# A change to a kernel

A Trainium2 kernel in raw Bass. Each change is traced through the code before it is run; then its result is given, and at the end why.

## The inputs

From the reference program:

~~~python
D_MODEL = 1024
BATCH = 1
SEQ = 512
DEPTH = 1
DEC_BATCH = 8
DEC_SEQ = 1
PAST_LEN = 256
PAGE_SIZE = 128
A_HEADS = 4
A_DQK = 64
A_DV = 2 * A_DQK
A_WIDTH = A_HEADS * A_DV
B_HEADS = 4
B_DH = 64
B_WIDTH = B_HEADS * B_DH
DILATED_GROUPS = ((128, 1), (512, 4), (2048, 16))
N_GROUPS = 3
N_MEM = 256
M_HEADS = 4
M_DH = 64
M_WIDTH = M_HEADS * M_DH
N_BRANCH = 3
Q_BLOCK = 128
RMS_EPS = 1e-6
NEG_INF = -1e30
IN_SPLIT_SIZES = (A_HEADS * 2 * A_DQK, A_HEADS * 2 * A_DQK, A_WIDTH, A_WIDTH,
                  N_GROUPS * 3 * B_WIDTH, B_WIDTH, M_WIDTH, M_WIDTH, N_BRANCH * D_MODEL)
IN_WIDTH = sum(IN_SPLIT_SIZES)
IN_SPLIT_POINTS = tuple(int(v) for v in np.cumsum(IN_SPLIT_SIZES)[:-1])
kernel_name = 'hybrid_diffattn_dilated_memory_decode_step'
~~~

The reference program's inputs, by name, type and shape:

~~~text
x_prompt: float32 [1, 512, 1024]
x_sample: float32 [8, 1, 1024]
mem_prompt: float32 [1, 256, 1024]
cache_diff_kv: float32 [1, 20, 128, 2, 4, 128]
page_table: int32 [8, 2]
cache_win1_kv: float32 [1, 8, 128, 2, 4, 64]
cache_win2_kv: float32 [1, 8, 256, 2, 4, 64]
cache_win3_kv: float32 [1, 8, 256, 2, 4, 64]
cache_mem_kv: float32 [1, 8, 256, 2, 4, 64]
g_norm: float32 [1, 1024]
w_in: float32 [1, 1024, 8192]
g_mem: float32 [1, 1024]
w_mem_kv: float32 [1, 1024, 512]
lambda_q1: float32 [1, 64]
lambda_k1: float32 [1, 64]
lambda_q2: float32 [1, 64]
lambda_k2: float32 [1, 64]
g_subln: float32 [1, 128]
w_proj_a: float32 [1, 512, 1024]
w_proj_b: float32 [1, 256, 1024]
w_proj_m: float32 [1, 256, 1024]
w_out: float32 [1, 1024, 1024]
g_final: float32 [1024]
~~~

## The kernel

This version passes the check below. Parts that the changes do not touch are left out, as marked.

~~~python
from contextlib import ExitStack
import numpy as np
import concourse.bass as bass
from concourse import mybir
D = 1024
T = 512
NS = 8
TT = T + NS
HALF = TT // 2
KT = D // 128
NMEM = 256
CW = 256
# ... lines 13 to 15 left out
QT = T // 128
W_A = 2 * 128 + 1
G_ROWS = (128, 64, 16)
DIL = (1, 4, 16)
# ... lines 20 to 32 left out
def build_kernel(nc, ins, outs):
# ... lines 34 to 38 left out
    SEQ = sum(PARTS, [])
    N_A, N_SECOND, N_BM, N_THIRD, N_OUT = (sum(map(len, PARTS[:i])) for i in range(1, 6))
# ... lines 41 to 55 left out
    cache_a = ins["cache_diff_kv"].rearrange("l n p s h d -> (l n) p s (h d)")
    cache_1 = ins["cache_win1_kv"].rearrange("l b p s h d -> (l b) p s (h d)")
    cache_2 = ins["cache_win2_kv"].rearrange("l b (j r) s h d -> (l b) j r s (h d)", r=DIL[1])
    cache_3 = ins["cache_win3_kv"].rearrange("l b (j r) s h d -> (l b) j r s (h d)", r=DIL[2])
    cache_m = ins["cache_mem_kv"].rearrange("l b (t p) s h d -> (l b) p t s (h d)", p=128)
# ... lines 61 to 69 left out
    q_rows = nc.dram_tensor("q_rows", [NS, 1536], f32, kind="Internal").ap()
    ctx = ExitStack()
    early = ExitStack()
    with ctx:
        def sb(name, shape, dt=f32, where=ctx):
            return where.enter_context(nc.sbuf_tensor(name, shape, dt))
        def sem(name):
            return ctx.enter_context(nc.semaphore(name))
# ... lines 78 to 87 left out
        ident = sb("ident_sb", [128, 128])
# ... lines 89 to 93 left out
        lamv = sb("lamv", [128, 8])
        gs = sb("gs", [128, 2])
        prod = sb("prod", [128, 1024], f32, early)
        stage = sb("stage", [128, 2, 512], f32, early)
        q_all = sb("q_all", [128, 2, 512], f32, early)
        early.close()
        sb("below_high", [128, 2 * 2 * TT], f32, early)
        early.close()
        gate = sb("gate", [128, 3, 2, TT])
        g_fin = sb("g_fin", [128, D])
        memh = sb("memh", [128, KT, NMEM], f32r, early)
        meml = sb("meml", [128, KT, NMEM], f32r, early)
        early.close()
        rsq_split = sb("rsq_split", [128, 2, 512], f32r, early)
        early.close()
        work = sb("work", [128, 4 * KT * NMEM // 2], f32, early)
# ... lines 110 to 113 left out
        region = sb("region", [128, 16 * TT], f32, early)
        qah = sb("qah", [128, 4, T], f32r, low)
        kah = sb("kah", [128, 4, T], f32r, low)
        low.close()
        v_b = sb("v_b", [128, 3, QT, 256], f32, early)
        bias_b = sb("bias_b", [128, 4, 518], f32, early)
        vT = sb("vT", [128, 4, TT], f32, early)
        ring = sb("ring", [128, 2, 2, 512], f32, early)
        kmT = sb("kmT", [128, 2, NMEM], f32, early)
# ... lines 123 to 128 stand in the diff
        early.close()
        sb("below_next_gate", [128, 6, TT], f32, low)
        next_gate = sb("next_gate", [128, 2, TT], f32, low)
        low.close()
        mixh = sb("mixh", [128, KT, TT], f32r, early)
        mixl = sb("mixl", [128, KT, TT], f32r, early)
        oh = sb("oh", [128, KT, TT], f32r, early)
        ol = sb("ol", [128, KT, TT], f32r, early)
        mix_t = sb("mix_t", [128, 2, 3, HALF], f32, early)
        wide_lo = sb("wide_lo", [128, KT, 512], f32r, early)
        mixs = sb("mixs", [128, KT, 40], f32r, early)
        early.close()
        y_cross = gate[0:NS, 2, :, :].rearrange("p a b -> p (a b)")
# ... lines 142 to 146 left out
        qbT = region[:, 0:6 * TT].rearrange("p (g h t) -> p g h t", g=3, h=2)
        kbT = region[:, 6 * TT:12 * TT].rearrange("p (g h t) -> p g h t", g=3, h=2)
        qmT = region[:, 12 * TT:14 * TT].rearrange("p (h t) -> p h t", h=2)
        g_row = ring[0:1, 0, :, :].rearrange("p a b -> p (a b)")
        sc = {"A": [work[:, 1024 * i:1024 * i + 1024] for i in range(3)] + [prod[:, :]],
              "B": [work[:, 768 * i:768 * i + 768] for i in range(3)]}
# ... lines 153 to 158 stand in the diff
        o = 0
        def cut(n):
            nonlocal o
            o += n
            return small[:, o - n:o]
# ... lines 164 to 195 left out
        OWN_A, OWN_M = 14 * TT, 14 * TT + 512
        own_a, own_m = region[:, OWN_A:OWN_A + 512], region[:, OWN_M:OWN_M + 512]
# ... lines 198 to 200 left out
        pj = [ctx.enter_context(nc.psum_tensor(f"pj{i}", [128, 512], f32)) for i in range(2)]
        ps = [ctx.enter_context(nc.psum_tensor(f"ps{i}", [128, 1024], f32)) for i in range(2)]
        pt_bank = ctx.enter_context(nc.psum_tensor("pt_bank", [128, 512], f32))
        po_bank = ctx.enter_context(nc.psum_tensor("po_bank", [128, 512], f32))
# ... lines 205 to 229 left out
        s_ev = sem("proj_evacuated")
# ... lines 231 to 249 left out
        s_ov = sem("o_var")
        s_ostd = sem("o_std")
        s_orc = sem("o_rstd")
        s_orh = sem("o_rstd_hi")
        s_orl = sem("o_rstd_lo")
# ... lines 255 to 261 stand in the diff
        s_new = sem("new_products")
        s_sT = sem("samples_transposed")
        s_snm = sem("samples_neg_max")
        s_sex = sem("samples_exp")
        s_sG = sem("samples_norm")
        s_saT = sem("samples_probsT")
        s_sev = sem("samples_probsT_copied")
        s_spv = sem("samples_pv")
# ... lines 270 to 303 left out
        def pj_of(u):
            return pj[0] if U0[N_BM] <= u < U0[N_THIRD] else pj[u % 2]
# ... lines 306 to 308 left out
        for kind, _ in SEQ:
# ... lines 310 to 312 left out
        JOBS = []
        def job(need, rows, srcs, stores, copies):
            JOBS.append((POS[need], rows, srcs, stores, copies))
        def tok(ap, t):
            return ap[:, 128 * t:128 * t + (128 if t < 4 else NS)]
# ... lines 318 to 322 left out
        for t in range(5):
            dst = diff_p[128 * t:128 * t + 128, 1, :] if t < 4 else diff_s[:, 1, :]
            job(("in", 5), 128 if t < 4 else NS, [tok(vT[:, h, :], t) for h in range(4)],
                [(dst, 0, 512)], [(v_a[:, t, :], 0, 512)] if t < 4 else [])
        for t in range(5):
            dst = diff_p[128 * t:128 * t + 128, 0, :] if t < 4 else diff_s[:, 0, :]
            job(("in", 3), 128 if t < 4 else NS, [tok(kaT[:, h, :], t) for h in range(4)],
                [(dst, 0, 512)], [])
        J_A = len(JOBS)
        job(("in", 17), NS, [tok(qaT[:, h, :], 4) for h in range(4)], [(q_rows[:, 0:512], 0, 512)], [])
        J_QA = len(JOBS)
        job(("in", 18), NS, [tok(qmT[:, h, :], 4) for h in range(2)], [(q_rows[:, 512:768], 0, 256)], [])
        J_QM = len(JOBS)
        for g in range(3):
            job(("in", 8 + 3 * g), NS, [tok(qbT[:, g, h, :], 4) for h in range(2)],
# ... lines 338 to 340 left out
        for g in range(3):
            vt = [vT[:, (2 * g) % 4 + h, :] for h in range(2)]
            need = ("in", 9 + 3 * g)
            for t in range(4):
                if g == 0 and t < 3:
                    job(need, 128, [tok(v, t) for v in vt], [], [(v_b[:, 0, t, :], 0, 256)])
                    continue
                if g == 0:
# ... lines 349 to 355 stand in the diff
                [(win_s[g], 0, 512)], [])
            J_G.append(len(JOBS))
        NJ = len(JOBS)
        PC = [0]
        OUTC = [0, 0]
        OUT_AT = []
        for J, (_, _, _, stores, copies) in enumerate(JOBS):
            PC.append(PC[-1] + len(copies))
            OUTC[J % 2] += 16 * len(stores)
            OUT_AT.append(OUTC[J % 2])
# ... lines 366 to 368 left out
        RINGS = [(k, b) for b in range(4) for k in "AM"]
        for b in range(4):
            RINGS += [("A", 4 + b), ("M", 4 + b), ("B", b)]
        K_AM = len(RINGS) - 1
        RINGS += [("B", b) for b in range(4, NS)]
        NK = len(RINGS)
        VISITS = {3 + 3 * b: b for b in range(NS)}
        BESIDE = {}
        seen = [0] * len(SEQ)
        for J, (n, *_) in enumerate(JOBS):
            BESIDE.setdefault((n + 1, 2 + seen[n] if n == 1 else 4 * seen[n] // 5), []).append(("job", J))
            seen[n] += 1
        for k in range(NK):
            if k < 8:
                at = (N_SECOND + 1 + k // 2, k % 2)
            elif k < 20:
                at = (N_SECOND + 5 + (k - 8) // 3, (k - 8) % 3)
            else:
                at = (N_BM - 2, k - 20)
            BESIDE.setdefault(at, []).append(("ring", k))
        for h in range(4):
            BESIDE.setdefault((N_SECOND + 3, h), []).append(("rstd", h))
        BESIDE.setdefault((N_BM - 1, 0), []).append(("probs_am", 0))
# ... lines 392 to 398 left out
        for k, (kind, _) in enumerate(RINGS):
# ... lines 400 to 433 left out
        def _(sp):
            def load_weights(m):
                n, s = divmod(m, 2)
                kind, j = SEQ[n]
# ... lines 438 to 446 left out
            def load_rows(t):
                src = x_m[128 * (t - 5):128 * (t - 4), :] if t >= 5 else x_s if t == 4 else x_p[128 * t:128 * t + 128, :]
                sp.dma_start(xin[t][0:(NS if t == 4 else 128), :], src).then_inc(s_xin[t], 16)
            load_rows(5)
            sp.dma_start(gm_rows, ins["g_mem"].rearrange("a (k p) -> (a k) p", p=128)).then_inc(s_gain[1], 16)
            sp.dma_start(ident[:, :], ins["c_ident"]).then_inc(s_ident, 16)
# ... lines 453 to 463 left out
            def store_rows(n):
                for J in (i for what, i in beside(n) if what == "job"):
                    _, rows, _, stores, _ = JOBS[J]
                    for dst, a, b in stores:
                        wait_staged(sp, J)
                        sp.dma_start(dst, stage[0:rows, J % 2, a:b]).then_inc(s_out[J % 2], 16)
# ... lines 470 to 473 left out
            for j, t in enumerate(OUT_TILES):
                for c in range(2):
                    sp.wait_ge(s_yo, 2 * j + c + 1)
                    cols = slice(512 * c, 512 * c + 512)
                    dst = y_p[128 * t:128 * t + 128, cols] if t < 4 else y_s[:, cols]
                    sp.dma_start(dst, y_nat[0:(128 if t < 4 else NS), t, cols]).then_inc(s_ys, 16)
            sp.wait_ge(s_ys, 160)
        @block.gpsimd
        def _(pool):
# ... lines 483 to 488 left out
            for i, n in enumerate(("lambda_q1", "lambda_k1", "lambda_q2", "lambda_k2")):
# ... lines 490 to 492 left out
            def copy_job(J):
                _, rows, _, _, copies = JOBS[J]
# ... lines 495 to 497 left out
                for dst, a, b in copies:
                    pool.tensor_copy(dst, stage[0:rows, J % 2, a:b]).then_inc(s_pc, 1)
            def load_ring(k):
                kind, b = RINGS[k]
                if k >= 2:
                    pool.wait_ge(s_km, k - 1)
                slot = ring[:, k % 2, :, :]
                row = q_rows[b:b + 1, :]
                for J in range({"A": J_QA, "M": J_QM, "B": J_QM}[kind] - 1, {"A": J_QA, "M": J_QM, "B": J_QB}[kind]):
                    pool.wait_ge(s_out[J % 2], OUT_AT[J])
                if kind == "A":
                    pool.dma_start(q_all[:, k % 2, :], row[:, 0:512].partition_broadcast(128).rearrange("p a d -> p (a d)")).then_inc(s_kr[k % 2], 16)
                elif kind == "M":
                    pool.dma_start(q_all[:, k % 2, 0:256], row[:, 512:768].partition_broadcast(128).rearrange("p a d -> p (a d)")).then_inc(s_kr[k % 2], 16)
                else:
                    pool.dma_start(q_all[:, k % 2, 0:256], row[:, 768:1024].partition_broadcast(128).rearrange("p a d -> p (a d)")).then_inc(s_kr[k % 2], 16)
                    pool.dma_start(q_all[0:64, k % 2, 256:512], row[:, 1024:1280].partition_broadcast(64).rearrange("p a d -> p (a d)")).then_inc(s_kr[k % 2], 16)
                    pool.dma_start(q_all[64:80, k % 2, 256:512], row[:, 1280:1536].partition_broadcast(16).rearrange("p a d -> p (a d)")).then_inc(s_kr[k % 2], 16)
                if kind == "A":
                    for t in range(2):
                        page = pool.value_load(pages[0:1, 2 * b + t:2 * b + t + 1], min_val=0,
                                               max_val=cache_a.shape[0] - 1)
                        pool.dma_start(slot[:, t, :], cache_a[bass.ds(page, 1), :, 0, :].rearrange("a p c -> (a p) c")).then_inc(s_kr[k % 2], 16)
                elif kind == "M":
                    pool.dma_start(slot[:, :, 0:256], cache_m[b, :, :, 0, :]).then_inc(s_kr[k % 2], 16)
                else:
                    pool.dma_start(slot[:, 0, 0:256], cache_1[b, :, 0, :]).then_inc(s_kr[k % 2], 16)
# ... lines 525 to 542 stand in the diff
                        copy_job(i)
# ... lines 544 to 551 stand in the diff
                    pool.dma_start(bias_a, ins["c_bias_a"]).then_inc(s_biasa, 16)
                run_beside(n)
            pool.wait_ge(s_pg, 16)
            pool.wait_ge(s_xn, 7)
            load_ring(0)
            load_ring(1)
            pool.wait_ge(s_pv, OA_UNITS)
            pool.dma_start(bias_b[:, :, :], ins["c_bias_b"]).then_inc(s_biasb, 16)
            pool.dma_start(bias_sa, ins["c_bias_sa"]).then_inc(s_sbl[0], 16)
            for n in range(N_SECOND, N_BM):
                run_beside(n)
                if n == N_BM - 2:
                    pool.wait_ge(s_nat, J_G[1])
                    pool.wait_ge(s_vn, 10)
# ... lines 566 to 572 stand in the diff
                pool.wait_ge(s_out[i], OUTC[i])
            pool.memset(mixs[:, :, :].bitcast(f32), 0.0).then_inc(s_mz, 1)
            pool.dma_start(g_fin[:, :], ins["g_final"].unsqueeze(0).partition_broadcast(128).rearrange("p a d -> p (a d)")).then_inc(s_gf, 16)
            pool.wait_ge(s_ev, U0[-1])
            for t in range(4):
                pool.dma_start(y_nat[:, t, :], x_p[128 * t:128 * t + 128, :]).then_inc(s_yl, 16)
            pool.dma_start(y_nat[0:NS, 4, :], x_s).then_inc(s_yl, 16)
        XORDER = [5, 6, 0, 1, 2, 3, 4]
        def rows_of(t):
            return NS if t == 4 else 128
# ... lines 583 to 587 left out
        def attn_slot(u):
# ... lines 589 to 591 left out
            if u < OB_UNITS:
                return "B", u // 4, u % 4
# ... lines 594 to 601 left out
        def _(pe):
# ... lines 603 to 634 left out
            def nat_job(J):
                need, rows, srcs, _, _ = JOBS[J]
                pe.wait_ge(s_ev, U0[need + 1])
# ... lines 638 to 642 left out
            def project_unit(n, k):
                kind, j = SEQ[n]
                if k == 0:
                    wait_low(pe, 2 * n)
                hi_m, lo_m = (memh, meml) if kind == "mem" else (xh, xl)
                tile, (a, b) = unit_part(n, k)
                u = U0[n] + k
                if u >= 2:
                    pe.wait_ge(s_ev, u if sole_bank(u) else u - 1)
                product(pj_of(u)[:, 0:b - a],
                        [(W_SLOT[n], kt, 128 * tile, 128, kt, a, b) for kt in range(KT)], hi_m, lo_m,
                        2 * n + 1 if k == 0 else None).then_inc(s_pj, 1)
            def project_chunk(n):
                for k in range(units_of(SEQ[n][0])):
                    project_unit(n, k)
                    for what, i in beside(n, k):
                        if what == "job":
                            nat_job(i)
                        elif what == "ring":
                            continue
                        elif what == "rstd":
                            broadcast_rstd(i)
                        elif what == "probs_am":
# ... lines 666 to 668 left out
            def broadcast_rstd(h):
# ... lines 670 to 674 left out
                dst = (pt_bank, po_bank)[h % 2][:, 0:512]
                own = pick[:, h:h + 1].to_broadcast([128, 128])
                pe.matmul(dst, own, rsq_split[:, 0, :], start=True, stop=False)
                pe.matmul(dst, own, rsq_split[:, 1, :], start=False, stop=True).then_inc(s_obc, 1)
            def scores_pair(u):
                _, p, q = attn_slot(u)
                hp = q // 2
                pe.wait_ge(s_bm, u)
# ... lines 683 to 689 stand in the diff
                    for S, rows in heads:
                        last = pe.matmul(S[32 * w:32 * w + 32, 0:256], qbT[rows, 0, hp, 128 * w + p:128 * w + 128:4],
                                         kbT[rows, 0, hp, k0:k0 + 256], start=True, stop=True)
                        if w == 3:
                            last.then_inc(s_S, 1)
            def scores(u):
                br, p, q = attn_slot(u)
                if br == "B":
# ... lines 698 to 700 left out
                S = ps[u % 2]
# ... lines 702 to 705 left out
                if br == "A":
# ... lines 707 to 710 left out
                    for i, (qx, kx) in enumerate(((qah, kah), (qah, kal), (qal, kah))):
                        for c in range(2):
                            rows = slice(64 * c, 64 * c + 64)
                            last = pe.matmul(S[:, 512 * c:512 * c + 128 * (q + 1)],
                                             qx[rows, p, 128 * q:128 * q + 128],
                                             kx[rows, p, 0:128 * (q + 1)], start=(i == 0), stop=(i == 2))
                else:
                    for hh in range(2):
                        rows = slice(64 * hh, 64 * hh + 64)
                        last = pe.matmul(S[:, 512 * hh:512 * hh + 256], qmT[rows, q, 128 * p:128 * p + 128],
                                         kmT[rows, q, :], start=True, stop=True)
                last.then_inc(s_S, 1)
            def transposes(u):
                br, p, q = attn_slot(u)
                pe.wait_ge(s_cb, u + 1)
                pe.wait_ge(s_te, u)
# ... lines 727 to 733 stand in the diff
                hp = q // 2
                pair = (u - OA_UNITS) // 2
                pe.wait_ge(s_te, u + 1)
                if pair == 0:
# ... lines 738 to 754 stand in the diff
                br, p, q = attn_slot(u)
                if br == "B":
                    if q % 2:
                        values_pair(u)
                    return
                pe.wait_ge(s_te, u + 1)
                P = pt[br][u % 2]
                if br == "A":
                    out = po_bank[:, 128 * q:128 * q + 128]
                    if q == 0 and p > 0:
                        pe.wait_ge(s_oe, p)
                    for k in range(q + 1):
                        last = pe.matmul(out, v_a[:, k, 128 * p:128 * p + 128], P[:, 128 * k:128 * k + 128],
                                         start=(k == 0), stop=(k == q))
                else:
                    pe.wait_ge(s_ob, OB_UNITS // 2 + u - OA_UNITS - OB_UNITS)
                    for k in range(2):
                        for hh in range(2):
                            out = po_bank[64 * hh:64 * hh + 64, 256:384]
                            cols = slice(128 * q + 64 * hh, 128 * q + 64 * hh + 64)
                            last = pe.matmul(out, vm[:, k, cols], P[:, 128 * (2 * hh + k):128 * (2 * hh + k) + 128],
# ... lines 776 to 802 left out
            def samples_rows_am():
# ... lines 804 to 806 left out
                for t in range(2):
                    pe.transpose(pt_bank[0:64, 128 * t:128 * t + 128], sa[:, t, :], ident[:, :])
                pe.matmul(pt_bank[0:64, 256:257], pm_a, ones[:, 0:1], start=True, stop=True).then_inc(s_sT, 1)
                for t in range(2):
                    last = pe.transpose(po_bank[0:32, 128 * t:128 * t + 128], smt[:, t, :], ident[:, :])
                last.then_inc(s_sT, 1)
            def samples_probs_am():
                pe.wait_ge(s_sG, 2)
                out = pt_bank[:, 288:448]
# ... lines 816 to 822 left out
            def samples_rows_b():
                pe.wait_ge(s_kd, NK)
                pe.wait_ge(s_new, 4)
                pe.wait_ge(s_sex, 2)
                pe.transpose(po_bank[0:32, 0:128], s_1, ident[:, :])
                pe.transpose(po_bank[0:32, 128:208], s_23[0:80, :], ident[0:80, 0:80])
                for g in range(3):
                    last = pe.matmul(po_bank[0:32, 208 + g:209 + g], pm_b[:, 32 * g:32 * g + 32], ones[:, 0:1],
                                     start=True, stop=True)
                last.then_inc(s_sT, 1)
            def samples_probs_b():
                pe.wait_ge(s_sG, 3)
                out = po_bank[:, 256:416]
                pe.matmul(out[:, 0:32], e_b[:, 0:128], g_b, start=True, stop=True)
                for g in range(3):
                    pe.matmul(out[:, 32 + 32 * g:64 + 32 * g], e_b[:, 208 + g:209 + g].to_broadcast([32, 128]), g_b,
# ... lines 839 to 858 stand in the diff
                pe.wait_ge(s_pv, NU)
                pe.wait_ge(s_fold, 4)
                for h in range(4):
                    last = pe.matmul(po_bank[:, 32 * h:32 * h + 32], ov_sa[:, 128 * h:128 * h + 128], fold[0:64, :],
                                     start=True, stop=True)
                last.then_inc(s_sot, 1)
                for c in range(4):
                    last = pe.matmul(pt_bank[:, 32 * c:32 * c + 32], ov_sb[:, 128 * c:128 * c + 128], fold[64:128, :],
# ... lines 867 to 872 left out
            pe.transpose(pj[1][:, 0:8], gm_rows, ident[0:8, 0:8]).then_inc(s_gm, 1)
# ... lines 874 to 892 left out
            pe.matmul(bank[3][:, 0:1], ones[0:1, :], lamv[0:1, 6:7], start=True, stop=True)
# ... lines 894 to 898 left out
            pe.wait_ge(s_ev, U0[N_A])
# ... lines 900 to 913 left out
            pe.wait_ge(s_ev, U0[N_BM])
            pe.wait_ge(s_km, NK)
# ... lines 916 to 941 left out
            pe.wait_ge(s_ev, U0[-1])
# ... lines 943 to 978 left out
        def wait_chunk_used(eng, n):
            kind, j = SEQ[n]
# ... lines 981 to 985 left out
        def _(act):
# ... lines 987 to 995 left out
            def evac_dest(key, tile, a, b):
                kind, j = key
                if kind == "mem":
                    return kmT[:, tile, a:b] if j == 0 else vT[:, 2 + tile, a:b]
                c = 2 * j + tile
                if j < 2:
                    return qaT[:, c, a:b]
                if j < 4:
                    return kaT[:, c - 4, a:b]
                if j < 6:
                    return vT[:, c - 8, a:b]
                if j < 8:
                    return oz[:, c - 12, a:b]
                if j < 17:
                    g, r = divmod(j - 8, 3)
                    if r == 2:
                        return vT[:, (2 * g) % 4 + tile, a:b]
                    return (qbT, kbT)[r][:, g, tile, a:b]
                if j == 17:
                    return oz[:, 4 + tile, a:b]
                if j == 18:
                    return qmT[:, tile, a:b]
                if j == 19:
                    return oz[:, 6 + tile, a:b]
                if j == 21:
                    return next_gate[:, tile, a:b]
                return gate[:, (j - 20) // 4, tile, a:b]
            def evacuate_unit(n, k):
                key = SEQ[n]
                kind, j = key
                if N_A <= n < N_SECOND or N_BM <= n < N_THIRD:
                    func = ACT.Copy
                elif kind == "in" and j >= 20:
                    func = ACT.Sigmoid
                elif kind == "in" and j in (6, 7, 17, 19):
# ... lines 1031 to 1033 left out
                if k == 0:
                    if key in V_GUARD:
                        act.wait_ge(s_nat, V_GUARD[key])
                    if key == ("in", 10):
                        act.wait_ge(s_oa, 4)
                    if key == ("in", 8):
                        act.wait_ge(s_new, 2)
                        act.wait_ge(s_nat, J_QA)
                    if key == ("in", 20):
                        act.wait_ge(s_kd, NK)
                        for i in range(2):
                            act.wait_ge(s_out[i], OUTC[i])
                tile, (a, b) = unit_part(n, k)
                u = U0[n] + k
                act.wait_ge(s_pj, u + 1)
                if key == ("in", 21):
# ... lines 1050 to 1056 stand in the diff
                    else:
                        g = (j - 10) // 3
                        dst = vn_b[:, 16 * g + 8 * tile:16 * g + 8 * tile + 8]
                    act.wait_ge(s_ev, u + 1)
                    act.activation(dst, evac_dest(key, tile, 512, TT), ACT.Copy).then_inc(s_vn, 1)
            def evacuate(n):
                for k in range(units_of(SEQ[n][0])):
                    evacuate_unit(n, k)
            def stage_job(J):
                _, rows, srcs, _, _ = JOBS[J]
                act.wait_ge(s_nat, J + 1)
                w = 128 * len(srcs)
# ... lines 1069 to 1071 left out
                act.activation(stage[0:rows, J % 2, 0:w], bank[J % 2][0:rows, 0:w], ACT.Copy).then_inc(s_stage, 1)
# ... lines 1073 to 1076 left out
            def exps(u):
                br, p, q = attn_slot(u)
                act.wait_ge(s_nm, u + 1)
                k4 = 2 * (u % 4)
                buf = sc[br][u % len(sc[br])]
                if br == "A":
# ... lines 1083 to 1087 left out
                elif br == "B":
# ... lines 1089 to 1096 left out
            def copy_probs(u):
                br, p, q = attn_slot(u)
# ... lines 1099 to 1101 left out
                P = pt[br][u % 2]
                w = 128 * (q + 1) if br == "A" else 512
                act.activation(P[:, 0:w], pt_bank[:, 0:w], ACT.Copy).then_inc(s_te, 1)
            def attention(which):
                a, b = RANGES[which]
                turned = TURNED[which]
                for s in range(a, b + turned + 2):
                    v = s - turned - 2
                    if which == "A" and a <= v < b and attn_slot(v)[2] == QT - 1:
                        h = attn_slot(v)[1]
                        act.wait_ge(s_pv, v + 1)
                        act.activation(oraw[:, h, 0:T], po_bank[:, :], ACT.Copy).then_inc(s_oe, 1)
# ... lines 1114 to 1162 left out
            act.activation(gm, pj[1][:, 0:8], ACT.Copy).then_inc(s_gm, 1)
# ... lines 1164 to 1191 left out
            act.activation(lamv[0:1, 2:4], lamv[0:1, 0:2], ACT.Exp).then_inc(s_lexp, 1)
# ... lines 1193 to 1196 left out
            for n in range(2, N_A):
# ... lines 1198 to 1201 left out
                if SEQ[n] == ("in", 3):
                    act.wait_ge(s_ev, U0[n + 1])
                    high_a(kaT, kah, 0)
                    high_a(kaT, kah, 1)
                if SEQ[n] in (("in", 0), ("in", 1)):
                    act.wait_ge(s_ev, U0[n + 1])
# ... lines 1208 to 1211 left out
            for h in range(4):
                act.activation(oraw_sq[h], oraw[:, h, 0:T], ACT.Square).then_inc(s_osq, 1)
            for n in range(N_SECOND, N_BM):
# ... lines 1215 to 1225 left out
                if n == N_SECOND:
                    act.wait_ge(s_ev, U0[N_SECOND])
                    act.activation(oz[:, 0:6, :], oz[:, 0:6, :], ACT.Silu).then_inc(s_silu, 1)
                if n == N_SECOND + 1:
                    act.wait_ge(s_ov, 1)
                    act.activation(rsq, pt_bank[:, 0:512], ACT.Sqrt, bias=eps[:, :]).then_inc(s_ostd, 1)
# ... lines 1232 to 1234 left out
            act.wait_ge(s_spv, NS)
            for i in range(2):
                act.activation(oh[:, 4 * i:4 * i + 4, 0:T], oz[:, 4 * i:4 * i + 4, 0:T], ACT.Copy).then_inc(s_oh, 1)
# ... lines 1238 to 1244 left out
            act.activation(oh[:, :, T:TT], oz[:, :, T:TT], ACT.Copy).then_inc(s_oh, 1)
            hi_split(N_THIRD + 2, (1,))
            for m in range(4):
# ... lines 1248 to 1263 left out
                if m == 3:
                    act.wait_ge(s_ml, 16)
                    act.wait_ge(s_mz, 1)
                    act.activation(mixs[:, :, 0:NS], mixh[:, :, T:TT], ACT.Copy).then_inc(s_ms, 1)
                    act.activation(mixs[:, :, 32:32 + NS], mixl[:, :, T:TT], ACT.Copy).then_inc(s_ms, 1)
                if m == 3:
                    hi_split(POS["out", 3])
            for i, (c, t) in enumerate(OUT_ORDER):
                r = rows_of(t)
                cols = slice(512 * c, 512 * c + 512)
                if t == 4:
                    act.wait_ge(s_po, i + 1)
                    act.activation(y_cross[:, cols], out_banks[i % 4][32:32 + NS, :], ACT.Copy).then_inc(s_yx, 1)
# ... lines 1277 to 1288 left out
        def _(dve):
# ... lines 1290 to 1357 left out
            dve.tensor_scalar(lamv[0:1, 6:7], lamv[0:1, 4:5], -LAM_INIT, None, ALU.add).then_inc(s_lam, 1)
# ... lines 1359 to 1361 left out
            def sample_scores(k):
                kind, b = RINGS[k]
# ... lines 1364 to 1393 left out
            def biased_max(u):
                br, p, q = attn_slot(u)
# ... lines 1396 to 1399 left out
                buf, S, k4 = sc[br][u % deep], ps[u % 2], 2 * (u % 4)
# ... lines 1401 to 1422 left out
            def normalise(u):
                br, p, q = attn_slot(u)
# ... lines 1425 to 1441 left out
            def gate_output(u):
                br, p, q = attn_slot(u)
# ... lines 1444 to 1449 left out
                dve.tensor_tensor(z, po_bank[:, 256:384], z, ALU.mult).then_inc(s_ob, 1)
            def attention(which):
                a, b = RANGES[which]
                for s in range(a, b + TURNED[which] + 1):
# ... lines 1454 to 1463 left out
                    if which == "BM" and s == a + 1:
                        dve.wait_ge(s_saT, 2)
                        dve.tensor_copy(aT[:, 192:288], po_bank[:, 288:384]).then_inc(s_sev, 1)
                        dve.wait_ge(s_ownb, 1)
                        own_columns(swork, 0, 0, po_bank[:, 256:288])
                        own_columns(swork, 0, 1, po_bank[:, 384:416], 80).then_inc(s_sev, 1)
# ... lines 1470 to 1484 left out
            def samples_norm(i, g):
                dve.wait_ge(s_sex, i + 1)
                link(dve.reciprocal(srs[0:32, i:i + 1], ssm[0:32, i:i + 1]))
                dve.tensor_scalar(g, ident[0:32, 0:32], srs[0:32, i:i + 1], None, ALU.mult).then_inc(s_sG, 1)
# ... lines 1489 to 1500 left out
            def norm_head(h):
# ... lines 1502 to 1505 left out
                dve.tensor_tensor(oz[:, h, 0:T], oz[:, h, 0:T], oraw[:, h, 0:T], ALU.mult).then_inc(s_oa, 1)
# ... lines 1507 to 1513 left out
            def samples_own_am():
# ... lines 1515 to 1520 left out
                own_columns(region, OWN_M, 1, pt_bank[:, 416:448]).then_inc(s_sev, 1)
                dve.wait_ge(s_ev, U0[N_BM - 1])
                for hh in range(2):
                    r = slice(64 * hh, 64 * hh + 64)
                    dve.tensor_tensor(pm_b[r, :].rearrange("p (g k h b) -> p g k h b", g=3, k=2, h=2)[:, :, :, hh, :],
                                      qbT[r, :, :, T:TT], kbT[r, :, :, T:TT], ALU.mult).then_inc(s_new, 1)
# ... lines 1527 to 1542 left out
            dve.wait_ge(s_ev, ev_of(("in", 1)))
            for c in range(2):
                r = slice(64 * c, 64 * c + 64)
                dve.tensor_tensor(pm_a[r, 32 * c:32 * c + 32].rearrange("p (h b) -> p h b", h=4),
                                  qaT[r, :, T:TT], kaT[r, :, T:TT], ALU.mult).then_inc(s_new, 1)
            dve.wait_ge(s_ident, 16)
            for i in range(4):
                r = slice(32 * i, 32 * i + 32)
                dve.tensor_copy(fold[r, :], ident[r, r]).then_inc(s_fold, 1)
            dve.wait_ge(s_biasa, 16)
            attention("A")
            for n in range(N_SECOND, N_BM):
# ... lines 1555 to 1572 left out
                if n == N_BM - 3:
                    dve.memset(own_a, 0.0).then_inc(s_own, 1)
                    dve.memset(own_m, 0.0).then_inc(s_own, 1)
# ... lines 1576 to 1580 left out
            def split_outputs(i):
                dve.wait_ge(s_oh, i + 1)
                dve.tensor_tensor(ol[:, 4 * i:4 * i + 4, 0:T], oz[:, 4 * i:4 * i + 4, 0:T],
                                  oh[:, 4 * i:4 * i + 4, 0:T].bitcast(f32), ALU.subtract).then_inc(s_ol, 1)
            dve.wait_ge(s_spv, NS)
            dve.tensor_copy(ov_sa, pj[1][0:64, :]).then_inc(s_sov, 1)
            dve.tensor_copy(ov_sb, pj[1][64:128, :]).then_inc(s_sov, 1)
# ... lines 1588 to 1618 left out
            dve.tensor_tensor(ol[:, :, T:TT], oz[:, :, T:TT], oh[:, :, T:TT].bitcast(f32), ALU.subtract).then_inc(s_ol, 1)
            lo_split(N_THIRD + 2)
            def mixed_lo(i):
                c, hf = divmod(i, 2)
                dve.wait_ge(s_mh, i + 1)
                cols = slice(HALF * hf, HALF * hf + HALF)
                dve.tensor_tensor(mixl[:, c, cols], mix_t[:, i % 2, 0, :], mixh[:, c, cols].bitcast(f32),
                                  ALU.subtract).then_inc(s_ml, 1)
            for m in range(4):
# ... lines 1628 to 1630 left out
                dve.wait_ge(s_ev, ev_of(("in", 28 + m)))
                for i in range(4 * m, 4 * m + 4):
                    tile, hf = (i // 2) % 2, i % 2
                    cols = slice(HALF * hf, HALF * hf + HALF)
# ... lines 1635 to 1654 left out
            def final_norm(j):
# ... lines 1656 to 1659 left out
                for c in range(2):
                    cols = slice(512 * c, 512 * c + 512)
                    dve.scalar_tensor_tensor(y_nat[0:r, t, cols], y_nat[0:r, t, cols], rstd[0:r, 8 + t:9 + t],
                                             g_fin[0:r, cols], ALU.mult, ALU.mult).then_inc(s_yo, 1)
# ... lines 1664 to 1683 left out
def constants():
# ... lines 1685 to 1696 left out
    rows = np.arange(64)
# ... lines 1698 to 1710 left out
def kernel(**inputs):
# ... lines 1712 to 1716 left out
    ins = {n[3:]: nc.dram_tensor(n, a.shape, mybir.dt.from_np(a.dtype), kind="ExternalInput").ap()
# ... lines 1718 to 1722 left out
~~~

## The check

Each version is built for the chip and then run in the instruction-level simulator with its race detector on. The run must end, and the outputs must be finite and agree with the reference within bounds. A version can fail by a data race, a semaphore race, a deadlock, NaN or inf, wrong values, a read of memory that it has not written, or a refusal by the build. The simulator fills memory that was never written with NaN and refuses most reads of bytes that still belong to an earlier tile. The race detector takes semaphore waits and drains, with what follows from them, as order. Queue order serves between TensorE's matmuls and transposes, except in the row-tile case below; on another engine it does not order a compute instruction's write after an earlier compute instruction's read, whatever the distance. It also counts as data races, when nothing orders them, two engines on one PSUM bank and 32-partition quadrant, reads included; two matmuls from different row tiles of one tiling mode into one bank and quadrant; and two Pool instructions in which different Q7 cores both read or both write the same 16 partitions, the cores being counted from each operand's start partition. A wait on an engine's compute instruction covers its earlier compute instructions. Most reads of SBUF or PSUM bytes last written under another tensor's name are refused, padding included.

## Change 1, to the kernel above

~~~diff
--- before.py
+++ after.py
@@ -123,6 +123,7 @@
         vm = sb("vm", [128, 2, 256], f32, early)
         small = sb("small", [128, 1100], f32, early)
         pages = sb("pages", [1, 16], i32, early)
+        narrow = sb("narrow", [128, 2, 512], f32, early)
         pick = sb("pick", [128, 4], f32r, early)
         pick_in = sb("pick_in", [128, 4], f32, early)
         mean_w = sb("mean_w", [128, 32], f32, early)
@@ -153,6 +154,8 @@
         pt = {"A": [work[:, 3072 + 512 * i:3584 + 512 * i] for i in range(2)],
               "B": [work[:, 2304 + 768 * i:3072 + 768 * i] for i in range(2)]}
         sc["M"], pt["M"] = sc["B"], pt["B"]
+        wide_rows = [g_fin[:, :].rearrange("p (t c) -> p t c", t=2), ring[:, 0, :, :]]
+        slim_rows = [narrow, ring[:, 1, :, :]]
         oraw = vT
         oraw_sq = [work[:, 512 * h:512 * h + 512] for h in range(4)]
         rsq = work[:, 2048:2560]
@@ -255,7 +258,7 @@
         s_obc = sem("o_rstd_bc")
         s_oa = sem("o_a_done")
         s_kr = [sem(f"ring_loaded{i}") for i in range(2)]
-        s_vr = sem("sample_values_loaded")
+        s_vr = [sem(f"sample_values_loaded{i}") for i in range(2)]
         s_pick = sem("pick_rounded")
         s_km = sem("k_multiplied")
         s_kd = sem("sample_scores")
@@ -349,7 +352,7 @@
                     srcs = [tok(kbT[:, 0, h, :], t) for h in range(2)] + [tok(v, t) for v in vt]
                     dst = win1_p
                 else:
-                    srcs = [kbT[:, g, h, t:T:4] for h in range(2)] + [v[:, t:T:4] for v in vt]
+                    srcs = [kbT[:, g, h, 128 * t:128 * t + 128] for h in range(2)] + [v[:, t:T:4] for v in vt]
                     dst = (win2_p, win3_p)[g - 1][t]
                 job(need, 128, srcs, [(dst, 0, 512)], [(v_b[:, g, t, :], 256, 512)])
             job(need, NS, [tok(kbT[:, g, h, :], 4) for h in range(2)] + [tok(v, 4) for v in vt],
@@ -525,18 +528,19 @@
                     pool.dma_start(slot[0:64, 1, 0:256], cache_2[b, :, 0, 0, :]).then_inc(s_kr[k % 2], 16)
                     pool.dma_start(slot[64:80, 1, 0:256], cache_3[b, :, 0, 0, :]).then_inc(s_kr[k % 2], 16)
             def load_values(b):
-                if b == 0:
+                if b == 1:
                     pool.wait_ge(s_km, NK)
-                else:
-                    pool.wait_ge(s_spv, b)
+                elif b > 1:
+                    pool.wait_ge(s_spv, b - 1)
+                wide, slim, there = wide_rows[b % 2], slim_rows[b % 2], s_vr[b % 2]
                 for t in range(2):
                     page = pool.value_load(pages[0:1, 2 * b + t:2 * b + t + 1], min_val=0,
                                            max_val=cache_a.shape[0] - 1)
-                    pool.dma_start(ring[:, 0, t, :], cache_a[bass.ds(page, 1), :, 1, :].rearrange("a p c -> (a p) c")).then_inc(s_vr, 16)
-                pool.dma_start(ring[:, 1, :, 0:256], cache_m[b, :, :, 1, :]).then_inc(s_vr, 16)
-                pool.dma_start(ring[:, 1, 0, 256:512], cache_1[b, :, 1, :]).then_inc(s_vr, 16)
-                pool.dma_start(ring[0:64, 1, 1, 256:512], cache_2[b, :, 0, 1, :]).then_inc(s_vr, 16)
-                pool.dma_start(ring[64:80, 1, 1, 256:512], cache_3[b, :, 0, 1, :]).then_inc(s_vr, 16)
+                    pool.dma_start(wide[:, t, :], cache_a[bass.ds(page, 1), :, 1, :].rearrange("a p c -> (a p) c")).then_inc(there, 16)
+                pool.dma_start(slim[:, :, 0:256], cache_m[b, :, :, 1, :]).then_inc(there, 16)
+                pool.dma_start(slim[:, 0, 256:512], cache_1[b, :, 1, :]).then_inc(there, 16)
+                pool.dma_start(slim[0:64, 1, 256:512], cache_2[b, :, 0, 1, :]).then_inc(there, 16)
+                pool.dma_start(slim[64:80, 1, 256:512], cache_3[b, :, 0, 1, :]).then_inc(there, 16)
             def run_beside(n):
                 for what, i in beside(n):
                     if what == "job":
@@ -544,8 +548,6 @@
                     elif what == "ring":
                         if i + 2 < NK:
                             load_ring(i + 2)
-                        elif i == NK - 1:
-                            load_values(0)
             for n in range(N_SECOND):
                 if n == 3:
                     pool.wait_ge(s_xt, 14)
@@ -566,7 +568,7 @@
                     pool.dma_start(bias_sb, ins["c_bias_sb"]).then_inc(s_sbl[1], 16)
             pool.wait_ge(s_nat, NJ)
             pool.memset(own_b, 0.0).then_inc(s_ownb, 1)
-            for b in range(1, NS):
+            for b in range(NS):
                 load_values(b)
             pool.wait_ge(s_so, 2)
             for i in range(2):
@@ -683,7 +685,8 @@
                 heads = [(ps[(u + hh) % 2], slice(64 * hh, 64 * hh + 64)) for hh in range(2)]
                 for g in (1, 2):
                     for S, rows in heads:
-                        pe.matmul(S[:, 128 + 128 * g:256 + 128 * g], qbT[rows, g, hp, p:T:4], kbT[rows, g, hp, p:T:4],
+                        pe.matmul(S[:, 128 + 128 * g:256 + 128 * g], qbT[rows, g, hp, 128 * p:128 * p + 128],
+                                  kbT[rows, g, hp, 128 * p:128 * p + 128],
                                   start=True, stop=True)
                 for w in range(4):
                     k0 = 128 * max(w - 1, 0)
@@ -727,7 +730,8 @@
                 if u == OA_UNITS:
                     pe.wait_ge(s_sev, 3)
                 for k in range(q + 1 if br == "A" else 4):
-                    last = pe.transpose(pt_bank[:, 128 * k:128 * k + 128], sc[br][u % len(sc[br])][:, 128 * k:128 * k + 128], ident[:, :])
+                    to = (1, 0, 2, 3)[k] if br == "B" else k
+                    last = pe.transpose(pt_bank[:, 128 * to:128 * to + 128], sc[br][u % len(sc[br])][:, 128 * k:128 * k + 128], ident[:, :])
                 last.then_inc(s_T, 1)
             def values_pair(u):
                 _, p, q = attn_slot(u)
@@ -738,17 +742,20 @@
                     pe.wait_ge(s_pc, PC[NJ])
                 else:
                     pe.wait_ge(s_ob, pair)
-                order = [(1, p, 256, 0, 128), (2, p, 384, 0, 128), (0, 0, 0, 0, 64)]
-                for w in range(1, 4):
-                    order.append((0, w, 128, 32 * w, 32 * w + 32))
-                    if w > 1:
-                        order.append((0, w - 1, 0, 32 * w, 32 * w + 32))
-                for i, (g, row, at, q0, q1) in enumerate(order):
+                order = [(1, p, 0, 128), (2, p, 0, 128)] + [(0, w, 32 * w, min(32 * w + 64, 128)) for w in range(4)]
+                for i, (g, row, q0, q1) in enumerate(order):
                     for hh in range(2):
                         cols = slice(128 * hp + 64 * hh, 128 * hp + 64 * hh + 64)
                         P = pt["B"][(u - 1 + hh) % 2]
-                        last = pe.matmul(po_bank[64 * hh:64 * hh + 64, 256 + q0:256 + q1], v_b[:, g, row, cols],
-                                         P[:, at + q0:at + q1], start=(i == 0), stop=(i == len(order) - 1))
+                        out, rhs = po_bank[64 * hh:64 * hh + 64, 256 + q0:256 + q1], P[:, q0:q1]
+                        if g:
+                            rhs = P[:, 128 + 128 * g:256 + 128 * g]
+                        elif row == 0:
+                            rhs = P[:, 128:192]
+                        elif row < 3:
+                            rhs = P[:, q0:q0 + 320].rearrange("p (a c) -> p a c", a=2)[:, :, 0:32]
+                            out = out.rearrange("p (a c) -> p a c", a=2)
+                        last = pe.matmul(out, v_b[:, g, row, cols], rhs, start=(i == 0), stop=(i == len(order) - 1))
                         if i == len(order) - 1:
                             last.then_inc(s_pv, 1)
             def values(u):
@@ -839,20 +846,21 @@
                               start=True, stop=True)
                 pe.matmul(out[0:80, 128:160], e_b[:, 128:208], g_b, start=True, stop=True).then_inc(s_saT, 1)
             def sample_values(b):
-                pe.wait_ge(s_vr, 96 * (b + 1))
+                wide, slim = wide_rows[b % 2], slim_rows[b % 2]
+                pe.wait_ge(s_vr[b % 2], 96 * (b // 2 + 1))
                 if b == 0:
                     pe.wait_ge(s_sev, 3)
                 first, end = b == 0, b == NS - 1
                 own_of = [slice(256 * t + 32 * b, 256 * t + 32 * b + 32) for t in range(2)]
                 for t in range(2):
-                    pe.matmul(pj[1][32 * t:32 * t + 32, 0:512], own_a[:, own_of[t]], ring[:, 0, t, :],
+                    pe.matmul(pj[1][32 * t:32 * t + 32, 0:512], own_a[:, own_of[t]], wide[:, t, :],
                               start=first, stop=end)
                 for t in range(2):
-                    pe.matmul(pj[1][64 + 32 * t:96 + 32 * t, 0:256], own_m[:, own_of[t]], ring[:, 1, t, 0:256],
+                    pe.matmul(pj[1][64 + 32 * t:96 + 32 * t, 0:256], own_m[:, own_of[t]], slim[:, t, 0:256],
                               start=first, stop=False)
                 for t, r in enumerate((128, 80)):
                     last = pe.matmul(pj[1][64 + 32 * t:96 + 32 * t, 256:512], own_b[0:r, own_of[t]],
-                                     ring[0:r, 1, t, 256:512], start=False, stop=end)
+                                     slim[0:r, t, 256:512], start=False, stop=end)
                 last.then_inc(s_spv, 1)
             def samples_outputs():
                 pe.wait_ge(s_sov, 2)
@@ -1050,7 +1058,17 @@
                     act.wait_ge(s_pv, NU)
                 elif kind == "in" and j >= 20 and (j - 20) % 4:
                     act.wait_ge(s_mx, 4 * ((j - 21) % 4) + 2 * tile + (1 if a else 0) + 1)
-                act.activation(evac_dest(key, tile, a, b), pj_of(u)[:, 0:b - a], func).then_inc(s_ev, 1)
+                g, r = divmod(j - 8, 3)
+                if kind == "in" and g in (1, 2) and r < 2:
+                    j0, j1 = a // 4, min(b, T) // 4
+                    row = (qbT, kbT)[r][:, g, tile, :]
+                    act.activation(row[:, 0:T].rearrange("p (x y) -> p x y", x=4)[:, :, j0:j1],
+                                   pj_of(u)[:, 0:4 * (j1 - j0)].rearrange("p (y x) -> p x y", x=4), func)
+                    if b > T:
+                        act.activation(row[:, T:b], pj_of(u)[:, T - a:b - a], func)
+                    act.activation(lamv[0:1, 7:8], lamv[0:1, 7:8], func).then_inc(s_ev, 1)
+                else:
+                    act.activation(evac_dest(key, tile, a, b), pj_of(u)[:, 0:b - a], func).then_inc(s_ev, 1)
                 if kind == "in" and a and (j in (4, 5) or j in (10, 13, 16)):
                     if j < 6:
                         dst = vn_a[:, 8 * (2 * j - 8 + tile):8 * (2 * j - 8 + tile) + 8]
~~~

### Trace

1. Hunks in order.
 - `narrow`: 4096 more bytes per partition in `early`, after `pages`.
 - `wide_rows`, `slim_rows`: sample values alternate between `g_fin`+`narrow` and `ring`.
 - `s_vr` becomes two semaphores.
 - Job sources: `kbT[:, g, h, 128 * t:128 * t + 128]` replaces `t:T:4`.
 - `load_values`: new waits and targets; its call inside `run_beside` is removed, and the loop becomes `range(NS)`.
 - `scores_pair`: contiguous 128-column slices for g = 1, 2.
 - `transposes`: for "B", PSUM blocks 0 and 1 swap.
 - `values_pair`: six row products instead of more window products.
 - `sample_values`: reads the alternating buffers.
 - `evacuate_unit`: permuted writes for j = 11, 12, 14, 15, and the `s_ev` increment moves to an activation on `lamv[0:1, 7:8]`.

2. Space and names. No total can be formed because several allocations are left out; growth is 4 KiB. Is every byte of `narrow` that is read written first? The DMAs fill `slim[:, :, 0:256]`, `slim[:, 0, 256:512]`, `slim[0:64, 1, 256:512]` and `slim[64:80, 1, 256:512]`. `sample_values` reads columns 0:256 of both t, then `slim[0:128, 0, 256:512]` and `slim[0:80, 1, 256:512]`. All are covered. `g_fin` is 1024 wide, so t = 2 and c = 512 fit, and both DMAs fill it.

3. `s_vr` counts. Each `load_values(b)` issues 2+1+1+1+1 = 6 DMAs, 96 in all. For b=0 PE waits `s_vr[0]` at 96, b=1 `s_vr[1]` at 96, b=2 `s_vr[0]` at 192, b=7 `s_vr[1]` at 384. Can load 2 fill the count for load 0? Load 2 waits `s_spv` at 1, which follows PE's wait for 96. Load 3 waits for 2, and load 7 waits for 6, which is the end of sample 5, the last user of that pair. The Trainium skill warns against two DMAs in flight sharing a semaphore; here each parity has at most one load in flight.

4. Buffer reuse. Load 0 touches only `g_fin` and `narrow`, so it needs no `s_km` wait. Load 1 is the first into `ring` and has `pool.wait_ge(s_km, NK)`, the wait that used to guard load 0. The later `g_final` DMA overwrites `g_fin`, last read by sample 6. Pool waits `s_so` at 2 before it; the increments of `s_so` are left out. Nothing printed shows this order broken.

5. Could the later start of load 0 deadlock? It now follows `pool.wait_ge(s_nat, NJ)` and the `own_b` memset. Those jobs belong to chunks before `N_BM`, while `sample_values(0)` needs `s_sev` at 3, which itself follows `s_ownb`. No printed cycle arises.

6. Permuted layout. Units are 260 columns wide, if `unit_part`, left out, halves TT. First half: a=0, b=260, j0=0, j1=65; the destination is [p, 4, 65], and the source is 260 columns viewed as (y x), also [p, 4, 65]. Second half: a=260, j0=65, j1=128, source 252 columns, then `row[:, T:b]` from `pj[:, 252:260]`. Token 4y+x lands at 128x+y, so 128p:128p+128 holds exactly tokens p::4. The scores and job sources agree, and `vT` stays unpermuted with its stride kept. `divmod(j - 8, 3)` selects 11, 12, 14 and 15 only.

7. `values_pair` with swapped blocks. P[0:128] now holds the second key block and P[128:256] the first. Row 0 uses P[128:192] for queries 0:64, as windows 0 and 1 both have tile 0 as first block. Row 1: q0=32, P[32:352] in two runs of 160, first 32 each, gives 32:64 (second block) and 192:224 (first block, queries 64:96). Row 2 gives 64:96 and 224:256. Row 3 uses P[96:128]. The outputs split as 2×32 for rows 1 and 2. The first matmul, with `start`, covers all 128 columns. Values come out right.

8. The moved increment. Do the unsignalled permuted writes reach readers in order? A wait on an engine's compute instruction covers its earlier compute instructions, so `s_ev` on the last ACT instruction serves for them.

9. What does that instruction touch? `act.activation(lamv[0:1, 7:8], lamv[0:1, 7:8], func).then_inc(s_ev, 1)` reads and writes the same four bytes in every one of these units. Is column 7 initialised? Its writer, if any, is left out; the PE broadcast of `lamv[0:1, 6:7]` into a [128,1] result suggests a column of this [128, 8] tensor, but that is unproven.

10. Are consecutive units ordered on those bytes? Take units u and u+1 of chunk j=11. ACT before the marker of u+1 waits `act.wait_ge(s_pj, u + 1)`, here value u+2. PE signals that after project unit u+1, which waited `s_ev` at `u - 1` of its own index, here u. That proves unit u−1 evacuated, not unit u. `sole_bank` is left out, but `pj_of` alternates two banks before `N_BM`, so the looser wait is the expected one.

11. Could something beside close it? `nat_job` waits `s_ev` at `U0[need + 1]`; a job placed in chunk n has need n−1, so it covers earlier chunks only. The own-engine wait `act.wait_ge(s_ev, u + 1)` stands under `j in (10, 13, 16)` and never runs for 11, 12, 14 or 15. So the write of marker u+1 has only ACT queue order against the read, and the write, of marker u. On ACT, queue order does not order a write after an earlier read, at any distance. The Trainium skill's VectorE page reports, for a ScalarE accumulator output used as the next op's `scale`, a stale read without a semaphore, so the engine's queue is no fence.

12. Other pairs on the same bytes: units u and u+2 are ordered, since project unit u+2 waits `s_ev` at u+1. Neighbours within each four-unit chunk are not. Lines 1215 to 1225 are left out and could hold a wait, but none is printed.

13. Weighing. The layout change, value products and double buffering trace correctly. The fault is the marker activation: adjacent units read and write `lamv[0:1, 7:8]` with no semaphore between them, on every schedule. An unwritten column 7 would be met slightly earlier but is only possible. A data race on `lamv` between ACT instructions is the expected first failure.

Verdict before the run: it fails with a data race (chance of passing: 23 in 100).

### Result

The version read memory that it had not written, or went out of bounds.

~~~text
RuntimeError: Attempt to read data for sbuf tensor lamv (id: 20) accessed memory that's uninitialized
~~~

## Trying a fix

The message says that a read of `lamv` met bytes never written. Change 1 adds one such read: `act.activation(lamv[0:1, 7:8], lamv[0:1, 7:8], func)`. Step 9 raised this and left it unproven. The printed `lamv` accesses touch columns 0 to 6, so the first permuted unit, of j = 11, likely reads column 7 as allocated. Initialising it would leave the overlap of adjacent units in steps 10 to 12. A repair must signal `s_ev` once per unit after all its copies. The last real copy can do that: the `row[:, T:b]` copy where `b > T`, otherwise the permuted copy. A wait on it covers the earlier copy, so the marker is unnecessary. No other printed line has this self-copy.

~~~diff
--- before.py
+++ after.py
@@ -1063,9 +1063,9 @@
                     j0, j1 = a // 4, min(b, T) // 4
                     row = (qbT, kbT)[r][:, g, tile, :]
-                    act.activation(row[:, 0:T].rearrange("p (x y) -> p x y", x=4)[:, :, j0:j1],
+                    last = act.activation(row[:, 0:T].rearrange("p (x y) -> p x y", x=4)[:, :, j0:j1],
                                    pj_of(u)[:, 0:4 * (j1 - j0)].rearrange("p (y x) -> p x y", x=4), func)
                     if b > T:
-                        act.activation(row[:, T:b], pj_of(u)[:, T - a:b - a], func)
-                    act.activation(lamv[0:1, 7:8], lamv[0:1, 7:8], func).then_inc(s_ev, 1)
+                        last = act.activation(row[:, T:b], pj_of(u)[:, T - a:b - a], func)
+                    last.then_inc(s_ev, 1)
                 else:
                     act.activation(evac_dest(key, tile, a, b), pj_of(u)[:, 0:b - a], func).then_inc(s_ev, 1)
~~~

The only added `lamv` access disappears, and with it the overlap of adjacent markers. Each unit still adds exactly one to `s_ev`, on its last copy, and the two copies write disjoint columns. No space or wait changes. The remaining risk lies in what the early stop hid: the new value loads. The printed layout and counts trace correctly, so a pass is more likely than not. Chance of passing: 82 in 100.

The patched version passed the check.

The pass confirms that the unit can signal on its last real copy and that no read of `lamv` column 7 is needed; the patched version was not run on a chip. This cures the fault and gives up no part of the layout, value or buffering change. The tries say the printed accesses "touch columns 0 to 6"; they name 0:2, 2:4, 4:5 and 6:7, and column 5 is not among them. Some lines that may write `lamv` are left out, and the message names the tensor but no column; that column 7 is the unwritten one follows from the message together with the pass once that single added read was gone.

## Why change 1 failed

The check refuses most reads of memory that was never written, this one included, a rule that comes from the check itself. Before the change each unit had one evacuating copy, which carried the increment, so no such read existed.

On a chip the marker would read leftover bytes and write them back to a cell no printed line uses; the outputs do not depend on it. For this read only the checker objects.

The trace in hindsight. Step 9 found the right bytes, then let them go: "Its writer, if any, is left out", and it took the `lamv[0:1, 6:7]` matmul as a hint, which it called unproven. That matmul writes `bank[3][:, 0:1]`, one PSUM column; it gives column 7 no writer. That a marker copies a cell onto itself is no sign of an earlier user of that cell. A new read with no printed writer should have outranked a hazard between markers.

Step 13 granted that an unwritten column 7 would be met earlier, but it ranked that as only possible and wrongly expected the race as the first failure. The race of steps 10 to 12, between one marker and the one before, fits the check's rule, but no run showed it; the patched version has no marker, so it lacks it. Step 11's accumulator example is a read after a write, a different hazard from the one argued.

To carry over. When a change adds an instruction that reads on-chip memory, even a dummy that only carries a semaphore increment, find the write that fills its input operand before its first execution; with no printed writer, rank the unwritten read above any race between later copies of it.
